# A change to a kernel

A Trainium2 kernel in Tile for eight cores. Each change is traced through the code before it is run; then its result is given, and at the end why.

## The inputs

From the reference program:

~~~python
D_MODEL = 1024
BATCH = 1
SEQ = 1024
DEPTH = 2
GRID_W = 64
N_EVEN = (DEPTH + 1) // 2
N_ODD = DEPTH // 2
EPS = 1e-6
DA_HEADS = 4
DA_HEAD_DIM = 64
DA_WIDTH = DA_HEADS * 2 * DA_HEAD_DIM
Q_BLOCK = 128
T5_BUCKETS = 32
T5_MAX_DIST = 128
LRU_WIDTH = D_MODEL // 2
LRU_BLOCKS = 8
LRU_BLOCK = LRU_WIDTH // LRU_BLOCKS
CONV_W = 4
CONV_PAD = (2, 1)
LRU_C = 8.0
EVEN_IN = 4 * DA_WIDTH + 2 * LRU_WIDTH
EVEN_MIX = DA_WIDTH + LRU_WIDTH
NA_HEADS = 16
NA_HEAD_DIM = 64
NA_WIDTH = NA_HEADS * NA_HEAD_DIM
NA_WIN_R = 8
NA_WIN_C = 16
ODD_IN = 4 * NA_WIDTH
kernel_name = "hybrid_diffattn_rglru_natten_encoder"
_drawn_inputs = setup_float32
def setup_float32(seed: int = 0) -> dict:
    key = jax.random.key(0)
    ks = jax.random.split(key, 24)
    f32 = jnp.float32
    D = D_MODEL
    nrm = lambda k, shape, s: jax.random.normal(k, shape, f32) * s
    a0 = jax.random.uniform(ks[16], (N_EVEN, 2, LRU_WIDTH), f32, 0.9, 0.999)
    p0 = a0 ** (1.0 / LRU_C)
    lru_lambda = jnp.log(p0) - jnp.log1p(-p0)
    return {
        "x": nrm(ks[0], (BATCH, SEQ, D), 1.0),
        "c": nrm(ks[1], (BATCH, D), 1.0),
        "ada_w": nrm(ks[2], (DEPTH, D, 3 * D), 0.5 * D ** -0.5),
        "ada_b": nrm(ks[3], (DEPTH, 3 * D), 0.01),
        "norm_g": 1.0 + nrm(ks[4], (DEPTH, D), 0.02),
        "final_g": 1.0 + nrm(ks[5], (D,), 0.02),
        "t5_table": nrm(ks[6], (DA_HEADS, T5_BUCKETS), 0.5),
        "even_w_in": nrm(ks[7], (N_EVEN, D, EVEN_IN), D ** -0.5),
        "even_w_out": nrm(ks[8], (N_EVEN, EVEN_MIX, D), EVEN_MIX ** -0.5),
        "da_lam": nrm(ks[9], (N_EVEN, 4, DA_HEAD_DIM), 0.1),
        "da_subln_g": 1.0 + nrm(ks[10], (N_EVEN, 2 * DA_HEAD_DIM), 0.02),
        "lru_conv_w": nrm(ks[11], (N_EVEN, CONV_W, LRU_WIDTH), CONV_W ** -0.5),
        "lru_conv_b": nrm(ks[12], (N_EVEN, LRU_WIDTH), 0.01),
        "lru_w_a": nrm(ks[13], (N_EVEN, 2, LRU_BLOCKS, LRU_BLOCK, LRU_BLOCK), LRU_BLOCK ** -0.5),
        "lru_b_a": nrm(ks[14], (N_EVEN, 2, LRU_WIDTH), 0.01),
        "lru_w_x": nrm(ks[15], (N_EVEN, 2, LRU_BLOCKS, LRU_BLOCK, LRU_BLOCK), LRU_BLOCK ** -0.5),
        "lru_b_x": nrm(ks[17], (N_EVEN, 2, LRU_WIDTH), 0.01),
        "lru_lambda": lru_lambda,
        "odd_w_in": nrm(ks[18], (N_ODD, D, ODD_IN), D ** -0.5),
        "odd_w_out": nrm(ks[19], (N_ODD, NA_WIDTH, D), NA_WIDTH ** -0.5),
        "na_rpb": nrm(ks[20], (N_ODD, NA_HEADS, 2 * NA_WIN_R - 1, 2 * NA_WIN_C - 1), 0.3),
    }
def setup_float32(seed=0):
    import zlib
    import numpy as np
    out = dict(_drawn_inputs(seed))
    spreads = {}
    factors = {'norm_g': 5.652,
     't5_table': 6.088,
     'da_lam': 8.0,
     'da_subln_g': 8.0,
     'lru_conv_b': 4.292,
     'lru_b_a': 8.0,
     'lru_b_x': 8.0,
     'na_rpb': 7.455}
    for name, (base, spread) in spreads.items():
        noise = np.random.default_rng([zlib.crc32(name.encode()), seed]).standard_normal(out[name].shape)
        drawn = base * np.exp(spread * noise) if base else spread * noise
        out[name] = __import__('jax').numpy.asarray(drawn.astype(out[name].dtype))
    for name, factor in factors.items():
        out[name] = (out[name] * factor).astype(out[name].dtype)
    return out
def setup_inputs():
    return {k: jnp.asarray(v).astype(jnp.bfloat16) for k, v in setup_float32(0).items()}
~~~

## The kernel

This version passes the check below. Parts that the changes do not touch are left out, as marked.

~~~python
import numpy as np
import ml_dtypes
import concourse.bass as bass
from concourse import mybir
from concourse.libnrt import PhysicalAddress
from concourse.replica_groups import get_dma_mask_from_physical, logical_to_physical_core_id
BF = mybir.dt.bfloat16
HF = mybir.dt.float16
F32 = mybir.dt.float32
A = mybir.AluOpType
AF = mybir.ActivationFunctionType
X = mybir.AxisListType.X
ALL = ("core_a", "core_b", "hbm")
GROUPS = [list(range(8))]
EPS = 1e-6
NEG = -1.0e30
def input_shard_spec():
    return {
        "x": (None, ALL, None),
        "ada_w": (None, None, ALL),
        "ada_b": (None, ALL),
        "lru_conv_w": (None, None, ALL),
# ... lines 23 to 29 left out
def _bucket(rel):
    nb, max_exact = 16, 8
    n = np.abs(rel)
    nf = np.maximum(n, 1).astype(np.float32)
    large = max_exact + (
        np.log(nf / np.float32(max_exact)) / np.float32(np.log(128 / max_exact)) * np.float32(nb - max_exact)
    ).astype(np.int32)
    large = np.minimum(large, nb - 1)
    return np.where(rel > 0, nb, 0) + np.where(n < max_exact, n, large)
# ... lines 39 to 60 left out
def kernel(tc, ins, outs):
    _body(tc, ins, outs, None)
def _body(tc, ins, outs, dbg):
    nc = tc.nc
    with (
        tc.sbuf_pool(name="sb", bufs=1) as sb,
        tc.sbuf_pool(name="wk", bufs=2) as wk,
        tc.psum_pool(name="ps", bufs=2) as ps,
        tc.tile_pool(name="dr", bufs=1, space=bass.MemoryType.DRAM) as dr,
    ):
        E = mybir.EngineType
        with tc.manual_schedule(engines={E.PE, E.Activation}):
            _emit(tc, nc, ins, outs, sb, wk, ps, dr, dbg or (lambda *a: None))
def _emit(tc, nc, ins, outs, sb, wk, ps, dr, dbg):
# ... lines 75 to 78 left out
    SYNC = mybir.DependencyInfo(mybir.DependencyClass.Sync, mybir.DependencyReason.DATA)
    def pp(shape, dt=F32, name="pp"):
        return ps.tile(shape, dt, name=name, tag="pp", bufs=2)
    def ps2(shape, dt=F32, name="S"):
        return ps.tile(shape, dt, name=name, tag="S", bufs=2)
    def ps1(shape, dt=F32, name="PT"):
        return ps.tile(shape, dt, name=name, tag="PT", bufs=2)
    def load(out, in_, gate=None, eng=None):
        d = (eng or nc.sync).dma_start(out=out, in_=in_)
        if gate is not None:
            tc.add_manual_dep(d.ins, gate.ins.name, SYNC)
        return d
    def warm(n):
        w = ps1([128, 512], name="warm")
        for _ in range(n):
            nc.tensor.matmul(w[:], lhsT=onesb[:], rhs=xrow[:, 0:512], start=True, stop=True)
    nc.scalar.preload_act_table_set("exp_and_others")
    xrow = sb.tile([128, 1024], BF, name="xrow")
    load(xrow[:], ins["x"][0])
    vra = sb.tile([30, 128], BF, name="vra")
    vrb = sb.tile([10, 128], BF, name="vrb")
    nc.vector.memset(vrb[:], 0.0)
    wab = sb.tile([128, 2, 128], BF, name="wab")
    nc.vector.memset(wab[:], 0.0)
    load(vra[0:8, :], ins["c"][0].rearrange("(r f) -> r f", f=128), eng=nc.scalar)
    pk = sb.tile([128, 256], HF, name="pk")
# ... lines 105 to 107 left out
    ada0 = sb.tile([128, 8, 384], BF, name="ada0", tag="ada0")
# ... lines 109 to 113 left out
    dalam = sb.tile([128, 4, 64], BF, name="dalam")
# ... lines 115 to 123 left out
    W0 = sb.tile([128, 8, 640], BF, name="W0", tag="W0")
    win0 = ins["even_w_in"][0].rearrange("(k p) (j c) -> p k j c", p=128, c=512)
    def load_w0(j, gate=None):
        load(W0[:, :, j * 128:(j + 1) * 128], win0[:, :, j, bass.ds(h_sp * 128, 128)], gate)
    t5c = sb.tile([32, 1], BF, name="t5c")
    onehot = sb.tile([32, 2048], BF, name="onehot", tag="oh")
# ... lines 130 to 134 left out
    mhalf = sb.tile([128, 8], F32, name="mhalf")
    nc.vector.memset(mhalf[:], -0.5)
    ones = sb.tile([128, 128], HF, name="ones")
    nc.vector.memset(ones[:], 1.0)
    onesb = sb.tile([128, 128], BF, name="onesb")
    nc.vector.memset(onesb[:], 1.0)
    cst = sb.tile([128, 3], F32, name="cst")
# ... lines 142 to 144 left out
    xpad = sb.tile([64, 1027], HF, name="xpad")
    nc.vector.memset(xpad[:, 0:2], 0.0)
    nc.vector.memset(xpad[:, 1026:1027], 0.0)
    RP = 768
    rz = sb.tile([2, RP], BF, name="rz")
    nc.vector.memset(rz[:], 0.0)
    def rstd_col(ssq, n, cols, name):
        ms = wk.tile([128, cols], F32, name=name + "_ms", tag="rs_ms")
        nc.vector.tensor_scalar(ms[:], ssq, 1.0 / n, EPS, A.mult, A.add)
        r = wk.tile([128, cols], F32, name=name, tag="rs_r")
        nc.gpsimd.tensor_tensor(r[:], ms[:], mhalf[:, 0:cols], A.pow)
        return r
    junk = sb.tile([128, 1024], BF, name="junk")
    identb = sb.tile([128, 128], BF, name="identb")
    nc.vector.tensor_copy(identb[:], ident)
    ssq0 = wk.tile([128, 2], F32, name="ssq0")
# ... lines 161 to 165 left out
    junk2 = sb.tile([128, 512], BF, name="junk2")
    nc.vector.tensor_tensor_reduce(junk2[:], xrow[:, 512:1024], xrow[:, 512:1024], 1.0, 0.0, A.mult, A.add,
                                   accum_out=ssq0[:, 1:2])
    sst = wk.tile([128, 1], F32, name="sst")
# ... lines 170 to 173 left out
    vc = sb.tile([128, 30], F32, name="vc")
    nc.vector.tensor_copy(vc[:], pv[:])
    th = wk.tile([128, 8], F32, name="th")
    nc.scalar.activation(th[:], vc[:, 0:8], AF.Tanh, scale=0.5)
    xh = sb.tile([128, 1024], HF, name="xh", tag="xh")
    for q in range(2):
        nc.vector.tensor_scalar(xh[:, q * 512:(q + 1) * 512], xrow[:, q * 512:(q + 1) * 512], r0[:], None, A.mult)
    cact = sb.tile([128, 8, 2], BF, name="cact")
    def c_act():
        nc.vector.scalar_tensor_tensor(th[:], th[:], 1.0, vc[:, 0:8], A.add, A.mult)
        nc.vector.tensor_scalar(th[:], th[:], 0.5, None, A.mult)
        nc.vector.tensor_copy(cact[:, :, 0], th[:])
        nc.vector.tensor_tensor(cact[:, :, 1], th[:], cact[:, :, 0], A.subtract)
    def mods_mm(l, ada):
        pm = (pp if l == 0 else ps1)([128, 3, 2], name="pm")
        for b in range(3):
            for k in range(8):
                nc.tensor.matmul(pm[:, b, :], lhsT=ada[:, k, b * 128:(b + 1) * 128], rhs=cact[:, k, :],
                                 start=(k == 0), stop=(k == 7))
        mod = sb.tile([128, 3], F32, name=f"mod{l}")
        nc.vector.tensor_tensor(mod[:], pm[:, :, 0], vc[:, 24 + 3 * l:27 + 3 * l], A.add)
        nc.vector.tensor_tensor(mod[:], pm[:, :, 1], mod[:], A.add)
        return mod
    def amul_of(l, modall):
        mf = modall[:].rearrange("p a b -> p (a b)")
        amul = sb.tile([128, 8], F32, name=f"amul{l}")
        nc.vector.scalar_tensor_tensor(amul[:], mf[:, 8:16], 1.0, vc[:, 8 + 8 * l:16 + 8 * l], A.add, A.mult)
        return mf, amul
    hs0 = sb.tile([128, 2, 8, 64], HF, name="hs0", tag="hs")
    hT = sb.tile([128, 2, 8, 512], HF, name="hT", tag="hbuf")
    modall0 = sb.tile([128, 8, 3], F32, name="modall0")
    with tc.collective(replica_groups=GROUPS, shared_outs=[hT[:], modall0[:]], sems=3) as cc:
        xps = []
        for q in range(2):
            xp = pp([128, 4, 128], HF, name="xhT")
            for k in range(4):
                kk = 4 * q + k
                nc.tensor.transpose(xp[:, k, :], xh[:, kk * 128:(kk + 1) * 128], ident)
            xps.append(xp)
        for c in range(2):
            for q in range(2):
                dst = hs0[:, c, 4 * q:4 * q + 4, :].rearrange("p k (r t) -> p k r t", r=2)
                src = xps[q][:].rearrange("p k (r c t) -> p c k r t", r=2, c=2)[:, c]
                if q == 0:
                    sent = nc.vector.tensor_copy(dst, src)
                else:
                    nc.scalar.copy(dst, src)
        c_act()
        def bc(c):
            return cc.remote_dma_broadcast_einops(hT[:, c], hs0[:, c].rearrange("p k t -> p (k t)"), remote_sem=cc.sems[c],
                                                  repeat="R p f -> S p R f")
        incs = [bc(0)]
        mod0 = mods_mm(0, ada0)
        inc2 = cc.remote_dma_broadcast_einops(modall0[:], mod0[:], remote_sem=cc.sems[2], repeat="R p f -> S p R f")
        incs.append(bc(1))
        cc.wait_inc(cc.sems[0], incs[0], acquire=[hT[:, 0]])
        cc.wait_inc(cc.sems[2], inc2, acquire=[modall0[:]])
        cc.wait_inc(cc.sems[1], incs[1], acquire=[hT[:, 1]])
    load_w0(0, sent)
    load_w0(3, sent)
    for d in range(2):
        sl = slice(d * 64, (d + 1) * 64)
        load(wab[sl, 0, sl], ins["lru_w_a"][0, d, 0])
        load(wab[sl, 1, sl], ins["lru_w_x"][0, d, 0])
    pvb = ps1([128, 10], BF, name="pvb")
    nc.tensor.transpose(pvb[:], vrb[:], identb[0:10, 0:10])
    vb = sb.tile([128, 10], F32, name="vb")
    nc.vector.tensor_copy(vb[:], pvb[:])
    ls = wk.tile([128, 2], F32, name="ls")
    for d in range(2):
        nc.vector.tensor_tensor_reduce(junk[:, 0:64], dalam[:, 2 * d, :], dalam[:, 2 * d + 1, :], 1.0, 0.0, A.mult, A.add,
                                       accum_out=ls[:, d:d + 1])
    hb = sb.tile([128, 2], F32, name="hb")
    nc.vector.tensor_scalar(hb[:], vb[:, 7:9], 0.5, None, A.mult)
    subl = sb.tile([128, 1], F32, name="subl")
    nc.vector.tensor_scalar(subl[:], vb[:, 0:1], 0.4, None, A.mult)
    dw = sb.tile([64, 4, 64], HF, name="dw")
# ... lines 251 to 253 left out
    le = wk.tile([128, 2], F32, name="le")
    nc.scalar.activation(le[:], ls[:], AF.Exp)
    spa = wk.tile([128, 1], F32, name="spa")
    nc.vector.tensor_scalar(spa[:], vb[:, 9:10], -1.0, None, A.mult)
    nc.vector.tensor_tensor(spa[:], spa[:], vb[:, 9:10], A.min)
    spt = wk.tile([128, 1], F32, name="spt")
    nc.scalar.activation(spt[:], spa[:], AF.Exp)
    spl = wk.tile([128, 1], F32, name="spl")
    nc.scalar.activation(spl[:], spt[:], AF.Ln, bias=cst[:, 0:1])
    nc.scalar.preload_act_table_set("exp_and_others")
    neglam = sb.tile([128, 1], F32, name="neglam")
    nc.vector.scalar_tensor_tensor(neglam[:], le[:, 1:2], -0.2, le[:, 0:1], A.add, A.subtract)
    spm = wk.tile([128, 1], F32, name="spm")
    nc.vector.tensor_scalar(spm[:], vb[:, 9:10], 0.0, None, A.min)
    sp4 = sb.tile([128, 2], F32, name="sp4")
# ... lines 269 to 272 left out
    for q in range(16):
        nc.tensor.matmul(pt5[:, q:q + 1], lhsT=onehot[:, q::16], rhs=t5c[:], start=True, stop=True)
    trow = sb.tile([128, 16], BF, name="trow")
    nc.vector.tensor_copy(trow[:], pt5[:])
    td = dr.tile([1, 2112], BF, name="td")
    load(td[0:1, bass.ds(m_sp * 64, 2048)].rearrange("o (p q) -> (o p) q", q=16), trow[:])
    xTp = ps2([128, 8, 128], BF, name="xTp")
    for k in range(8):
        nc.tensor.transpose(xTp[:, k, :], xrow[:, k * 128:(k + 1) * 128], identb[:])
    xT = sb.tile([128, 8, 128], BF, name="xT")
# ... lines 283 to 286 left out
    def affine(c):
        for k in range(8):
            t = hT[:, c, :, k * 64:(k + 1) * 64]
            aff.append(nc.vector.tensor_scalar(t, t, amul0[:, k:k + 1], mf0[:, k:k + 1], A.mult, A.add))
    def proj(c, wsl, tag=pp):
        p = tag([128, 512], name="pj")
        for k in range(8):
            nc.tensor.matmul(p[:].rearrange("p (r t) -> p r t", t=64), lhsT=W0[:, k, wsl],
                             rhs=hT[:, c, :, k * 64:(k + 1) * 64], start=(k == 0), stop=(k == 7))
        return p
    pid_pe = nc.tensor.partition_id()
    m_pe = pid_pe % 2
    hTm = hT[:].rearrange("p c r (k m t) -> p c r k m t", m=2, t=32)
    def proj_m(c, wsl, tag=pp):
        p = tag([128, 256], name="pj")
        for k in range(8):
            nc.tensor.matmul(p[:].rearrange("p (r t) -> p r t", t=32), lhsT=W0[:, k, wsl],
                             rhs=hTm[:, c, :, k, bass.ds(m_pe, 1), :], start=(k == 0), stop=(k == 7))
        return p
    kT = sb.tile([128, 16, 2, 32], HF, name="kT")
    vT = sb.tile([128, 16, 2, 32], HF, name="vT")
    qT = sb.tile([128, 4, 128], HF, name="qT")
    sga = sb.tile([128, 512], HF, name="sga")
    tga = sb.tile([128, 512], F32, name="tga", tag="tga")
    sgb = sb.tile([128, 16, 2, 32], HF, name="sgb")
    tgb = sb.tile([128, 16, 2, 32], F32, name="tgb", tag="ta")
    def proj_k(c):
        p = proj(c, slice(128, 256))
        nc.scalar.copy(kT[:, :, c, :], p[:].rearrange("p (r t) -> p r t", t=32))
    def proj_v(c):
        p = proj(c, slice(256, 384))
        nc.scalar.copy(vT[:, :, c, :], p[:].rearrange("p (r t) -> p r t", t=32))
    def proj_q(c):
        p = proj_m(c, slice(0, 128))
        nc.vector.tensor_scalar(qT[:, 2 * c:2 * c + 2, ::-1], p[:].rearrange("p (b i) -> p b i", i=128), 0.125, None, A.mult)
    def proj_ga(c):
        sl = slice(c * 256, (c + 1) * 256)
        p = proj_m(c, slice(384, 512))
        nc.scalar.activation(tga[:, sl], p[:], AF.Tanh, scale=0.5)
        nc.vector.scalar_tensor_tensor(sga[:, sl], tga[:, sl], 1.0, p[:], A.add, A.mult)
    def proj_xg(c):
        p = proj(c, slice(512, 640))
        pr = p[:].rearrange("p (r t) -> p r t", t=32)
        nc.vector.tensor_copy(xpad[:, 2:1026].rearrange("p (r c t) -> p r c t", c=2, t=32)[:, :, c, :], pr[0:64])
        nc.scalar.activation(tgb[64:128, :, c, :], pr[64:128], AF.Tanh, scale=0.5)
        nc.vector.scalar_tensor_tensor(sgb[64:128, :, c, :], tgb[64:128, :, c, :], 1.0, pr[64:128], A.add, A.mult)
    st = {}
    def att_S(b):
        tiles = []
        for mm in range(2):
            S = ps2([128, 1024])
            lo, hi = mm * 64, (mm + 1) * 64
            for n in range(2):
                nc.tensor.matmul(S[:, n * 512:(n + 1) * 512], lhsT=qT[lo:hi, b, :],
                                 rhs=kT[lo:hi].rearrange("p a b c -> p (a b c)")[:, n * 512:(n + 1) * 512],
                                 start=True, stop=True)
            tiles.append(S)
        st[b] = dict(S=tiles, nS=[], nmx=[], P=[], sm=[], D=[])
        for mm in range(2):
            nS = wk.tile([128, 1024], F32, name="nS", tag="nS")
            nmx = wk.tile([128, 1], F32, name="nmx", tag="nmx", bufs=6)
            x0 = 544 - 512 * (b % 2) - 32 * (b // 2)
            nc.vector.tensor_tensor_reduce(nS[:], tiles[mm][:], G[:, x0:x0 + 1024], -1.0, 3.0e38, A.add, A.min,
                                           accum_out=nmx[:])
            st[b]["nS"].append(nS)
            st[b]["nmx"].append(nmx)
    def att_exp(b, mm):
        P = wk.tile([128, 1024], HF, name="P", tag="P", bufs=4)
        sm = wk.tile([128, 1], F32, name="sm", tag="sm", bufs=6)
        nc.scalar.activation(P[:], st[b]["nS"][mm][:], AF.Exp, bias=st[b]["nmx"][mm][:], scale=-1.0, accum_out=sm[:])
        rr = wk.tile([128, 1], F32, name="rr", tag="rr", bufs=6)
        dv = nc.vector.reciprocal(rr[:], sm[:])
        D = wk.tile([128, 128], HF, name="D", tag="D", bufs=6)
        eng = nc.vector if b < 2 else nc.gpsimd
        if mm == 0:
            eng.tensor_scalar(D[:], flip, rr[:], None, A.mult)
        else:
            eng.tensor_scalar(D[:], flip, rr[:], neglam[:], A.mult, A.mult)
        st[b]["P"].append(P)
        st[b]["D"].append(D)
        return dv
    def att_PT(b):
        PT = wk.tile([128, 8, 128], HF, name="PTs", tag="PTs", bufs=3)
        for q in range(2):
            pt = ps1([128, 4, 128], name="pt")
            for j in range(4):
                kb = 4 * q + j
                for mm in range(2):
                    nc.tensor.matmul(pt[:, j, :], lhsT=st[b]["P"][mm][:, kb * 128:(kb + 1) * 128], rhs=st[b]["D"][mm][:],
                                     start=(mm == 0), stop=(mm == 1))
            if q == 0:
                nc.scalar.copy(PT[:, 0:4, :], pt[:])
            else:
                nc.vector.tensor_copy(PT[:, 4:8, :], pt[:])
        st[b]["PT"] = PT
    def att_AV(b):
        O = pp([128, 128], name="O")
        for kb in range(8):
            nc.tensor.matmul(O[:], lhsT=st[b]["PT"][:, kb, :], rhs=V[:, kb, :], start=(kb == 0), stop=(kb == 7))
        st[b]["O"] = O
    def att_norm(b):
        O = st[b]["O"]
        osq = wk.tile([128, 128], F32, name="osq")
        oss = wk.tile([128, 1], F32, name="oss")
        nc.vector.tensor_copy(osq[:], O[:])
        nc.vector.tensor_tensor_reduce(junk[:, 0:128], osq[:], osq[:], 1.0, 0.0, A.mult, A.add, accum_out=oss[:])
        rst = rstd_col(oss[:], 128, 1, "ro")
        On = wk.tile([128, 128], HF, name="On")
        nc.scalar.mul(On[:], osq[:], rst[:])
        st[b]["On"] = On
    def att_out(b):
        OT = pp([128, 128], HF, name="OT")
        nc.tensor.transpose(OT[:], st[b]["On"][:], ident)
        c, g = b // 2, b % 2
        nc.vector.scalar_tensor_tensor(asends[c][:, 4 * g:4 * g + 4, :].rearrange("p a b -> p (a b)"), OT[:], subl[:],
                                       sga[:, b * 128:(b + 1) * 128], A.mult, A.mult)
    asends = [sb.tile([128, 8, 32], HF, name=f"asend{c}") for c in range(2)]
    G = sb.tile([128, 1568], BF, name="G")
# ... lines 405 to 407 left out
    rpd = dr.tile([2, RP], BF, name="rpd")
# ... lines 409 to 416 left out
    ada1 = sb.tile([128, 8, 384], BF, name="ada1", tag="ada1")
    load(ada1[:], ins["ada_w"][1].rearrange("(k p) f -> p k f", p=128), gate)
    wo0b = sb.tile([128, 4, 1024], BF, name="wo0b")
    wb_src = ins["even_w_out"][0, 512:1024, :].rearrange("(r two p) f -> two p r f", p=64, two=2)
    load(wo0b[64:128], wb_src[0], gate)
    load(wo0b[0:64], wb_src[1], gate)
    wo0a = sb.tile([128, 4, 1024], BF, name="wo0a", tag="ada0")
    load(wo0a[:], ins["even_w_out"][0, 0:512, :].rearrange("(h p) f -> p h f", p=128), gate)
    G1 = sb.tile([128, 2, 500], BF, name="G1")
    mk = sb.tile([128, 1920], BF, name="mk", tag="oh")
    load(mk[:], mk_d[:, :], gate)
    fgb = sb.tile([128, 512], BF, name="fgb")
# ... lines 429 to 433 left out
    proj_xg(1)
    att_S(0)
    xc = sb.tile([128, 1024], HF, name="xc")
    for n in range(2):
        p = ps1([128, 512], name="pcv")
        for j in range(4):
# ... lines 440 to 444 left out
            nc.tensor.matmul(p[64:128, :], lhsT=dw[:, j, :], rhs=rev, start=(j == 0), stop=(j == 3))
        nc.scalar.activation(xc[:, n * 512:(n + 1) * 512], p[:], AF.Identity, bias=vb[:, 1:2])
    ta = sb.tile([128, 1024], F32, name="ta", tag="ta")
    tx = sb.tile([128, 1024], F32, name="tx", tag="tx")
    for n in range(2):
        sl = slice(n * 512, (n + 1) * 512)
        p = ps1([128, 512], name="pz")
        nc.tensor.matmul(p[:], lhsT=wab[:, 0, :], rhs=xc[:, sl], start=True, stop=True)
        nc.scalar.activation(ta[:, sl], p[:], AF.Tanh, bias=hb[:, 0:1], scale=0.5)
        p = ps1([128, 512], name="pz")
        nc.tensor.matmul(p[:], lhsT=wab[:, 1, :], rhs=xc[:, sl], start=True, stop=True)
        nc.scalar.activation(tx[:, sl], p[:], AF.Tanh, bias=hb[:, 1:2], scale=0.5)
        if n == 0:
            proj_ga(0)
    proj_q(1)
    att_S(1)
    att_exp(0, 0)
    att_exp(0, 1)
    aa = sb.tile([128, 1024], F32, name="aa", tag="aa")
    nc.scalar.activation(aa[:], ta[:], AF.Exp, bias=sp4[:, 0:1], scale=sp4[:, 0:1])
    a2 = sb.tile([128, 1024], F32, name="a2", tag="sq")
    nc.vector.scalar_tensor_tensor(a2[:], aa[:], 0.9999999, aa[:], A.min, A.mult)
    uu = sb.tile([128, 1024], F32, name="uu", tag="uu")
    nc.gpsimd.tensor_scalar(tx[:], tx[:], 1.0, None, A.add)
    nc.gpsimd.tensor_tensor(uu[:], tx[:], xc[:], A.mult)
    mu = sb.tile([128, 1024], F32, name="mu", tag="mu")
    proj_ga(1)
    nc.scalar.preload_act_table_set("natural_log_exp_and_others")
    att_PT(0)
    proj_v(0)
    att_exp(1, 0)
    att_exp(1, 1)
    att_S(2)
    nc.scalar.activation(mu[:], a2[:], AF.Ln, bias=cst[:, 0:1], scale=-1.0)
    nc.scalar.activation(mu[:], mu[:], AF.Exp, bias=cst[:, 1:2], scale=0.5)
    proj_v(1)
    mod1 = mods_mm(1, ada1)
    V = sb.tile([128, 8, 128], HF, name="V")
    vp = ps1([128, 8, 128], HF, name="vp")
    vTf = vT[:].rearrange("p a b c -> p (a b c)")
    for r in range(8):
        nc.tensor.transpose(vp[:, r, :], vTf[:, r * 128:(r + 1) * 128], ident)
    nc.vector.tensor_copy(V[:], vp[:])
    att_exp(2, 0)
    att_exp(2, 1)
    nc.vector.tensor_tensor(uu[:], uu[:], mu[:], A.mult)
    hh = sb.tile([128, 1024], HF, name="hh")
    nc.vector.tensor_tensor_scan(hh[:], aa[:], uu[:], 0.0, A.mult, A.add)
    att_AV(0)
    att_norm(0)
    att_PT(1)
    att_S(3)
    att_AV(1)
    att_norm(1)
    bsend = sb.tile([128, 1024], HF, name="bsend")
    mixb = sb.tile([128, 8, 128], HF, name="mixb")
    mixas = [sb.tile([128, 8, 32], HF, name=f"mixa{c}") for c in range(2)]
    modall1 = sb.tile([128, 8, 3], F32, name="modall1")
    mixc = sb.tile([128, 4, 128], HF, name="mixc")
    W1 = sb.tile([128, 8, 4, 128], BF, name="W1", tag="ada1")
    win1 = ins["odd_w_in"][0].rearrange("(k p) (j c) -> p k j c", p=128, c=1024)
    x1T = sb.tile([128, 2, 8, 64], F32, name="x1T", tag="sq")
    x1b = sb.tile([128, 2, 8, 64], HF, name="x1b", tag="xh")
    hs1 = sb.tile([128, 2, 8, 64], HF, name="hs1", tag="hs")
    h1 = sb.tile([128, 2, 8, 512], HF, name="h1", tag="hbuf")
    wo1 = []
    Bm = [[[None] * 3 for _ in range(2)] for _ in range(2)]
    def mask(hh_, rh, ty):
        c0, w = ((8, 24), (0, 32), (0, 24))[ty]
        mo = rh * 960 + (0, 288, 672)[ty]
        bt = sb.tile([128, 12, w], BF, name=f"bm{hh_}{rh}{ty}")
        y0 = 124 - 124 * rh + c0
        src = G1[:, hh_, y0:y0 + 372 - 31 + w]
        src = bass.AP(src.tensor, src.offset, [src.ap[0], [31, 12], [1, w]])
        nc.vector.tensor_tensor(bt[:], src, mk[:, mo:mo + 12 * w].rearrange("p (a b) -> p a b", b=w), A.add)
        Bm[hh_][rh][ty] = bt
    dg = sb.tile([128, 8, 128], HF, name="dg", tag="xh2")
    gb = sb.tile([128, 1024], BF, name="gb")
    def gate1():
        for n in range(2):
            p = ps1([128, 512], name="pg")
            nc.tensor.matmul(p[:], lhsT=ones[:], rhs=dg[:, 4 * n:4 * n + 4, :].rearrange("p a b -> p (a b)"),
                             start=True, stop=True)
            nc.scalar.copy(gb[:, n * 512:(n + 1) * 512], p[:])
    def lru_tail():
        for n in range(2):
            p = pp([128, 512], name="ph")
            nc.tensor.matmul(p[64:128, :], lhsT=ident[:, 0:64], rhs=hh[:, n * 512:(n + 1) * 512], start=True, stop=False)
            s0 = 1023 - n * 512
            src = hh[:, s0 - 511:s0 + 1]
            rev = bass.AP(src.tensor, src.offset + 511, [src.ap[0], [-1, 512]])
            nc.tensor.matmul(p[64:128, :], lhsT=ident[:, 64:128], rhs=rev, start=False, stop=True)
            nc.vector.tensor_tensor(bsend[64:128, n * 512:(n + 1) * 512], p[64:128, :],
                                           sgb[64:128].rearrange("p a b c -> p (a b c)")[:, n * 512:(n + 1) * 512], A.mult)
    with tc.collective(replica_groups=GROUPS, shared_outs=[mixb[64:128], mixas[0][:], mixas[1][:], modall1[:], h1[:]],
                       sems=6) as cc:
        att_PT(2)
        att_exp(3, 0)
        lru_tail()
        inc = cc.remote_dma_broadcast_einops(mixb[64:128], bsend[64:128].rearrange("p (s f) -> p s f", s=8),
                                             remote_sem=cc.sems[0], rearrange="R p S f -> S p R f")
        cc.wait_inc(cc.sems[0], inc, acquire=[mixb[64:128]])
        mb_src = mixb[64:128].rearrange("p (r two) f -> p two r f", two=2)
        load(mixc[0:64], mb_src[:, 1])
        nc.gpsimd.tensor_copy(mixc[64:128], mb_src[:, 0])
        mixcv = mixc[:].rearrange("p r (a c t) -> p r c a t", a=2, c=2)
        def send_a(c):
            i = cc.remote_dma_broadcast_einops(mixas[c][:], asends[c][:], remote_sem=cc.sems[1 + c], rearrange="R p S f -> S p R f")
            cc.wait_inc(cc.sems[1 + c], i, acquire=[mixas[c][:]])
        ys = {}
        def l0_mm(c, part):
            if part == 0:
                ys[c] = [pp([128, 4, 64], name="yT") for _ in range(2)]
                for blk in range(8):
                    for r in range(4):
                        nc.tensor.matmul(ys[c][blk // 4][:, blk % 4, :].rearrange("p (a t) -> p a t", a=2),
                                         lhsT=wo0b[:, r, blk * 128:(blk + 1) * 128], rhs=mixcv[:, r, c],
                                         start=(blk % 4 == 0 and r == 0), stop=False, skip_group_check=True)
                return
            for blk in range(8):
                y = ys[c][blk // 4][:, blk % 4, :]
                for h in range(4):
                    nc.tensor.matmul(y, lhsT=wo0a[:, h, blk * 128:(blk + 1) * 128],
                                     rhs=mixas[c][:, 2 * h:2 * h + 2, :].rearrange("p a b -> p (a b)"),
                                     start=False, stop=(h == 3), skip_group_check=True)
            for blk in range(8):
                y = ys[c][blk // 4][:, blk % 4, :]
                nc.vector.scalar_tensor_tensor(x1T[:, c, blk, :].rearrange("p (a t) -> p a t", a=2),
                                               y.rearrange("p (a t) -> p a t", a=2), mf0[:, 16 + blk:17 + blk],
                                               xT[:, blk, :].rearrange("p (a c t) -> p c a t", a=2, c=2)[:, c], A.mult, A.add)
        sqss = {}
        def l0_sq(c):
            sqss[c] = wk.tile([128, 8, 64], BF, name="sqs")
            for q in range(2):
                nc.scalar.activation(sqss[c][:, 4 * q:4 * q + 4], x1T[:, c, 4 * q:4 * q + 4], AF.Square)
        def l0_fin(c):
            pss = ps1([128, 64], name="pss")
            for blk in range(8):
                nc.tensor.matmul(pss[:], lhsT=onesb[:], rhs=sqss[c][:, blk, :], start=(blk == 0), stop=(blk == 7))
            rb = wk.tile([128, 64], F32, name="rb")
            nc.scalar.activation(rb[:], pss[:], AF.Ln, bias=cst[:, 2:3], scale=1.0 / 1024)
            nc.scalar.activation(rb[:], rb[:], AF.Exp, scale=-0.5)
            for k in range(8):
                last = nc.vector.scalar_tensor_tensor(hs1[:, c, k, :], x1T[:, c, k, :], amul1[:, k:k + 1], rb[:], A.mult, A.mult)
            i = cc.remote_dma_broadcast_einops(h1[:, c], hs1[:, c].rearrange("p k t -> p (k t)"), remote_sem=cc.sems[4 + c],
                                               repeat="R p f -> S p R f")
            cc.wait_inc(cc.sems[4 + c], i, acquire=[h1[:, c]])
            return last
        inc2 = cc.remote_dma_broadcast_einops(modall1[:], mod1[:], remote_sem=cc.sems[3], repeat="R p f -> S p R f")
        cc.wait_inc(cc.sems[3], inc2, acquire=[modall1[:]])
        att_out(0)
        att_out(1)
        send_a(0)
        dbg("asend0", asends[0][:])
        dlast = att_exp(3, 1)
        with tc.issue_after(dlast.ins):
            for ty in range(2):
                for rh in range(2):
                    mask(0, rh, ty)
                    mask(1, rh, ty)
        att_AV(2)
        att_norm(2)
        att_PT(3)
        mf1, amul1 = amul_of(1, modall1)
        for k in range(8):
            nc.gpsimd.tensor_scalar(dg[:, k, :], ident, mf1[:, 16 + k:17 + k], None, A.mult)
        for j in (1, 0, 2, 3):
            load(W1[:, :, j, :], win1[:, :, j, bass.ds(pid_sp * 128, 128)])
        wo1h = []
        for q, t in enumerate(("W0", "wo1b")):
            w = sb.tile([128, 4, 1024], BF, name=f"wo1{q}", tag=t)
            load(w[:], ins["odd_w_out"][0, q * 512:(q + 1) * 512, :].rearrange("(r p) f -> p r f", p=128), gate)
            wo1h.append(w)
        wo1 = [wo1h[r // 4][:, r % 4, :] for r in range(8)]
        l0_mm(0, 0)
        l0_mm(0, 1)
        att_AV(3)
        att_norm(3)
        att_out(2)
        l0_sq(0)
        att_out(3)
        send_a(1)
        l0_fin(0)
        gate1()
        l0_mm(1, 0)
        l0_mm(1, 1)
        l0_sq(1)
        fin = l0_fin(1)
        dbg("asend1", asends[1][:])
        dbg("bsend", bsend[64:128])
        dbg("x1T", x1T[:])
    nc.scalar.preload_act_table_set("exp_and_others")
    sh1 = sb.tile([128, 8, 2], HF, name="sh1")
# ... lines 638 to 644 left out
    bj = sb.tile([128, 6], F32, name="bj")
    nc.vector.tensor_copy(bj[:, 0:4], pb[:, :, 0])
    nc.vector.tensor_tensor(bj[:, 0:4], pb[:, :, 1], bj[:, 0:4], A.add)
    nc.vector.tensor_scalar(bj[:, 4:5], bj[:, 0:1], 0.125, None, A.mult)
    nc.vector.tensor_scalar(bj[:, 5:6], bj[:, 3:4], 0.5, None, A.mult)
    q1 = sb.tile([128, 4, 256], HF, name="q1")
    k1 = sb.tile([128, 16, 2, 32], HF, name="k1")
    v1 = sb.tile([128, 16, 2, 32], HF, name="v1")
    sg1 = sb.tile([128, 16, 2, 32], HF, name="sg1")
    tg1 = sb.tile([128, 16, 2, 32], HF, name="tg1", tag="tx")
    def proj1(c, j):
        p = pp([128, 512], name="pj1")
        for k in range(8):
            nc.tensor.matmul(p[:].rearrange("p (r t) -> p r t", t=64), lhsT=W1[:, k, j, :],
                             rhs=h1[:, c, :, k * 64:(k + 1) * 64], start=(k == 0), stop=(k == 7))
        pr = p[:].rearrange("p (r t) -> p r t", t=32)
        if j == 0:
            q1b = q1[:]
            q1r = bass.AP(q1b.tensor, q1b.offset + 512 * c + 255, [q1b.ap[0], [-16, 16], [256, 2], [-1, 16]])
            nc.scalar.activation(q1r, pr.rearrange("p r (b t) -> p r b t", t=16), AF.Identity, bias=bj[:, 4:5], scale=0.125)
        elif j == 1:
            nc.scalar.activation(k1[:, :, c, :], pr, AF.Identity, bias=bj[:, 1:2])
        elif j == 2:
            nc.vector.tensor_scalar(v1[:, :, c, :], pr, bj[:, 2:3], None, A.add)
        else:
            zg = wk.tile([128, 16, 32], HF, name="zg", bufs=1)
            nc.vector.tensor_scalar(zg[:], pr, bj[:, 3:4], None, A.add)
            nc.scalar.activation(tg1[:, :, c, :], zg[:], AF.Tanh, scale=0.5)
            nc.vector.scalar_tensor_tensor(sg1[:, :, c, :], tg1[:, :, c, :], 1.0, zg[:], A.add, A.mult)
    k1g = k1[:].rearrange("p r c t -> p r (c t)")
    v1g = v1[:].rearrange("p r c t -> p r (c t)")
    sg1g = sg1[:].rearrange("p r c t -> p r (c t)")
    dbg("q1", q1[:])
    wins = [(0, 24), (8, 32), (24, 32), (40, 24)]
    tiles = [(rh, cb) for cb in range(4) for rh in range(2)]
    nsends = [sb.tile([128, 16, 32], HF, name=f"nsend{c}") for c in range(2)]
    V1 = sb.tile([128, 16, 128], HF, name="V1", tag="aa")
    s1 = {}
    def na_S(i):
        rh, cb = tiles[i]
        w0, w = wins[cb]
        S = ps2([128, 2, 512], name="S1")
        for hd in range(2):
            lo, hi = hd * 64, (hd + 1) * 64
            nc.tensor.matmul(S[:, hd, 0:12 * w], lhsT=q1[lo:hi, cb, (1 - rh) * 128:(2 - rh) * 128],
                             rhs=k1g[lo:hi, 4 * rh:4 * rh + 12, w0:w0 + w], start=True, stop=True)
        s1[i] = dict(S=S, P=[], D=[])
    def na_soft(i):
        rh, cb = tiles[i]
        n = 12 * wins[cb][1]
        ty = (0, 1, 1, 2)[cb]
        S = s1[i]["S"]
        nS = wk.tile([128, 2, 384], F32, name="nS1", tag="nS")
        P = wk.tile([128, 2, 384], HF, name="P1", tag="P", bufs=4)
        for hd in range(2):
            nmx = wk.tile([128, 1], F32, name="nmx1", tag="nmx", bufs=6)
            nc.vector.tensor_tensor_reduce(nS[:, hd, 0:n], S[:, hd, 0:n], Bm[hd][rh][ty][:].rearrange("p a b -> p (a b)"),
                                           -1.0, 3.0e38, A.add, A.min, accum_out=nmx[:])
            sm = wk.tile([128, 1], F32, name="sm1", tag="sm", bufs=6)
            nc.scalar.activation(P[:, hd, 0:n], nS[:, hd, 0:n], AF.Exp, bias=nmx[:], scale=-1.0, accum_out=sm[:])
            rr = wk.tile([128, 1], F32, name="rr1", tag="rr", bufs=6)
            nc.vector.reciprocal(rr[:], sm[:])
            D = wk.tile([128, 128], HF, name="D1", tag="D", bufs=6)
            nc.gpsimd.tensor_scalar(D[:], flip, rr[:], 0.5, A.mult, A.mult)
            s1[i]["P"].append(P[:, hd])
            s1[i]["D"].append(D)
    def na_PT(i):
        rh, cb = tiles[i]
        ck = 4 * wins[cb][1]
        s1[i]["PT"] = []
        for hd in range(2):
            pt = ps1([128, 3, 128], name="pt1")
            for j in range(3):
                nc.tensor.matmul(pt[0:ck, j, :], lhsT=s1[i]["P"][hd][:, j * ck:(j + 1) * ck], rhs=s1[i]["D"][hd][:],
                                 start=True, stop=True)
            PT = wk.tile([128, 3, 128], HF, name="PT1", tag="PTs", bufs=3)
            if hd == 0:
                nc.scalar.copy(PT[0:ck], pt[0:ck])
            else:
                nc.vector.tensor_copy(PT[0:ck], pt[0:ck])
            s1[i]["PT"].append(PT)
    def na_AV(i):
        rh, cb = tiles[i]
        ck = 4 * wins[cb][1]
        O = pp([128, 128], name="O1")
        for hd in range(2):
            lo, hi = hd * 64, (hd + 1) * 64
            for j in range(3):
                nc.tensor.matmul(O[lo:hi, :], lhsT=V1[0:ck, cb * 4 + rh + j, lo:hi], rhs=s1[i]["PT"][hd][0:ck, j, :],
                                 start=(j == 0), stop=(j == 2))
        cc0 = 16 * (cb % 2)
        nc.vector.tensor_tensor(nsends[cb // 2][:, 8 * rh:8 * rh + 8, cc0:cc0 + 16], O[:].rearrange("p (r c) -> p r c", c=16),
                                sg1g[:, 8 * rh:8 * rh + 8, 16 * cb:16 * cb + 16], A.mult)
    def v_rows(cb):
        w0, w = wins[cb]
        vw = sb.tile([128, 16, w], HF, name=f"vw{cb}")
        nc.vector.tensor_copy(vw[:], v1g[:, :, w0:w0 + w])
        vps = pp([128, 4, 128], HF, name="vps")
        for rg in range(4):
            nc.tensor.transpose(vps[0:4 * w, rg, :], vw[:, 4 * rg:4 * rg + 4, :].rearrange("p a b -> p (a b)"), ident)
        nc.scalar.copy(V1[0:4 * w, cb * 4:cb * 4 + 4, :], vps[0:4 * w])
# ... lines 746 to 775 left out
    pair = sb.tile([128, 128], F32, name="pair")
    for n in range(2):
        nc.vector.tensor_tensor(pair[:, 64 * n:64 * n + 64], ident[:, 0:64], ident[:, 64:128], A.add)
    mixns = [sb.tile([128, 8, 64], HF, name=f"mixn{c}") for c in range(2)]
    every = sb.tile([128, 2, 8, 512], BF, name="every", tag="hbuf")
    obs = [sb.tile([128, 512], BF, name=f"ob{c}") for c in range(2)]
    ov = outs[0][0].rearrange("(r a c t) (n f) -> c n a t r f", r=8, a=2, c=2, n=2)
    with tc.collective(replica_groups=GROUPS, shared_outs=[mixns[0][:], mixns[1][:], every[:]], sems=4) as cc:
        def send_n(c):
            i = cc.remote_dma_broadcast_einops(mixns[c][:], nsends[c][:].rearrange("p (s a) c -> p s (a c)", s=8),
                                               remote_sem=cc.sems[c], rearrange="R p S f -> S p R f")
            cc.wait_inc(cc.sems[c], i, acquire=[mixns[c][:]])
        def out_res(c, p2):
            for n in range(2):
                for j in range(4):
                    nc.tensor.matmul(p2[64 * n:64 * n + 64, j * 128:(j + 1) * 128], lhsT=x1b[:, c, 4 * n + j, :], rhs=ident,
                                     start=(j == 0), stop=False, skip_group_check=True)
        def out_mm(c, p2, rs):
            for r in rs:
                for n in range(2):
                    nc.tensor.matmul(p2[64 * n:64 * n + 64, :], lhsT=mixns[c][:, r, :], rhs=wo1[r][:, n * 512:(n + 1) * 512],
                                     start=False, stop=(r == 7), skip_group_check=True)
        def out_norm(c, p2):
            fs = wk.tile([128, 1], F32, name="fs")
            nc.scalar.activation(junk[:, 0:512], p2[:], AF.Square, accum_out=fs[:])
            pf = ps1([128, 1], name="pf")
            nc.tensor.matmul(pf[:], lhsT=pair[:], rhs=fs[:], start=True, stop=True)
            rf = wk.tile([128, 1], F32, name="rf")
            nc.scalar.activation(rf[:], pf[:], AF.Ln, bias=cst[:, 2:3], scale=1.0 / 1024)
            nc.scalar.activation(rf[:], rf[:], AF.Exp, scale=-0.5)
            nc.vector.scalar_tensor_tensor(obs[c][:], p2[:], rf[:], fgb[:], A.mult, A.mult)
        def gather():
            for arm in tc.SwitchCoreId([mybir.EngineType.Pool]):
# ... lines 809 to 816 left out
                if r == 0:
                    for c in range(2):
                        cc.wait_inc(cc.sems[2 + c], sum(bin(m).count("1") for m in masks), acquire=[every[:, c]])
        def store(c):
            with tc.If(pid_sp == 0):
                for q in range(4):
                    n, a = q // 2, q % 2
                    nc.sync.dma_start(out=ov[c, n, a], in_=every[32 * q:32 * q + 32, c])
# ... lines 825 to 853 left out
        p2s.append(ps2([128, 512], name="p2"))
# ... lines 855 to 865 left out
~~~

## The check

Each version is built for the chip and then run in the instruction-level simulator with its race detector on. The run must end, and the outputs must be finite and agree with the reference within bounds. A version can fail by a data race, a semaphore race, a deadlock, NaN or inf, wrong values, a read of memory that it has not written, or a refusal by the build. The simulator fills memory that was never written with NaN and refuses most reads of bytes that still belong to an earlier tile. Tile gives a tile its slot at its first write; tiles of one tag take their slots in the order in which the code first writes them, while other ready work may be reordered; a deadlock over slots is found when the kernel is built.

## Change 1, to the kernel above

~~~diff
--- before.py
+++ after.py
@@ -319,9 +319,14 @@
     def proj_q(c):
         p = proj_m(c, slice(0, 128))
         nc.vector.tensor_scalar(qT[:, 2 * c:2 * c + 2, ::-1], p[:].rearrange("p (b i) -> p b i", i=128), 0.125, None, A.mult)
-    def proj_ga(c):
+    gap = {}
+    def proj_ga(c, tail=True):
+        gap[c] = proj_m(c, slice(384, 512))
+        if tail:
+            proj_ga_tail(c)
+    def proj_ga_tail(c):
         sl = slice(c * 256, (c + 1) * 256)
-        p = proj_m(c, slice(384, 512))
+        p = gap[c]
         nc.scalar.activation(tga[:, sl], p[:], AF.Tanh, scale=0.5)
         nc.vector.scalar_tensor_tensor(sga[:, sl], tga[:, sl], 1.0, p[:], A.add, A.mult)
     def proj_xg(c):
@@ -357,7 +362,7 @@
         rr = wk.tile([128, 1], F32, name="rr", tag="rr", bufs=6)
         dv = nc.vector.reciprocal(rr[:], sm[:])
         D = wk.tile([128, 128], HF, name="D", tag="D", bufs=6)
-        eng = nc.vector if b < 2 else nc.gpsimd
+        eng = nc.vector
         if mm == 0:
             eng.tensor_scalar(D[:], flip, rr[:], None, A.mult)
         else:
@@ -377,8 +382,9 @@
             if q == 0:
                 nc.scalar.copy(PT[:, 0:4, :], pt[:])
             else:
-                nc.vector.tensor_copy(PT[:, 4:8, :], pt[:])
+                ev = nc.vector.tensor_copy(PT[:, 4:8, :], pt[:])
         st[b]["PT"] = PT
+        return ev
     def att_AV(b):
         O = pp([128, 128], name="O")
         for kb in range(8):
@@ -388,11 +394,17 @@
         O = st[b]["O"]
         osq = wk.tile([128, 128], F32, name="osq")
         oss = wk.tile([128, 1], F32, name="oss")
-        nc.vector.tensor_copy(osq[:], O[:])
-        nc.vector.tensor_tensor_reduce(junk[:, 0:128], osq[:], osq[:], 1.0, 0.0, A.mult, A.add, accum_out=oss[:])
-        rst = rstd_col(oss[:], 128, 1, "ro")
         On = wk.tile([128, 128], HF, name="On")
-        nc.scalar.mul(On[:], osq[:], rst[:])
+        if b < 2:
+            nc.vector.tensor_copy(osq[:], O[:])
+            nc.vector.tensor_tensor_reduce(junk[:, 0:128], osq[:], osq[:], 1.0, 0.0, A.mult, A.add, accum_out=oss[:])
+            rst = rstd_col(oss[:], 128, 1, "ro")
+            nc.scalar.mul(On[:], osq[:], rst[:])
+        else:
+            nc.scalar.activation(osq[:], O[:], AF.Square, accum_out=oss[:])
+            nc.scalar.activation(oss[:], oss[:], AF.Ln, bias=cst[:, 2:3], scale=1.0 / 128)
+            nc.scalar.activation(oss[:], oss[:], AF.Exp, scale=-0.5)
+            nc.scalar.mul(On[:], O[:], oss[:])
         st[b]["On"] = On
     def att_out(b):
         OT = pp([128, 128], HF, name="OT")
@@ -468,33 +480,35 @@
     nc.gpsimd.tensor_scalar(tx[:], tx[:], 1.0, None, A.add)
     nc.gpsimd.tensor_tensor(uu[:], tx[:], xc[:], A.mult)
     mu = sb.tile([128, 1024], F32, name="mu", tag="mu")
-    proj_ga(1)
+    proj_ga(1, False)
+    att_exp(1, 0)
+    proj_ga_tail(1)
+    proj_v(0)
+    att_S(2)
+    att_exp(1, 1)
     nc.scalar.preload_act_table_set("natural_log_exp_and_others")
+    proj_v(1)
     att_PT(0)
-    proj_v(0)
-    att_exp(1, 0)
-    att_exp(1, 1)
-    att_S(2)
     nc.scalar.activation(mu[:], a2[:], AF.Ln, bias=cst[:, 0:1], scale=-1.0)
     nc.scalar.activation(mu[:], mu[:], AF.Exp, bias=cst[:, 1:2], scale=0.5)
-    proj_v(1)
-    mod1 = mods_mm(1, ada1)
     V = sb.tile([128, 8, 128], HF, name="V")
     vp = ps1([128, 8, 128], HF, name="vp")
     vTf = vT[:].rearrange("p a b c -> p (a b c)")
     for r in range(8):
         nc.tensor.transpose(vp[:, r, :], vTf[:, r * 128:(r + 1) * 128], ident)
     nc.vector.tensor_copy(V[:], vp[:])
+    mod1 = mods_mm(1, ada1)
     att_exp(2, 0)
+    att_PT(1)
     att_exp(2, 1)
+    att_AV(0)
+    att_S(3)
     nc.vector.tensor_tensor(uu[:], uu[:], mu[:], A.mult)
     hh = sb.tile([128, 1024], HF, name="hh")
     nc.vector.tensor_tensor_scan(hh[:], aa[:], uu[:], 0.0, A.mult, A.add)
-    att_AV(0)
     att_norm(0)
-    att_PT(1)
-    att_S(3)
     att_AV(1)
+    att_exp(3, 0)
     att_norm(1)
     bsend = sb.tile([128, 1024], HF, name="bsend")
     mixb = sb.tile([128, 8, 128], HF, name="mixb")
@@ -538,35 +552,27 @@
                                            sgb[64:128].rearrange("p a b c -> p (a b c)")[:, n * 512:(n + 1) * 512], A.mult)
     with tc.collective(replica_groups=GROUPS, shared_outs=[mixb[64:128], mixas[0][:], mixas[1][:], modall1[:], h1[:]],
                        sems=6) as cc:
-        att_PT(2)
-        att_exp(3, 0)
-        lru_tail()
-        inc = cc.remote_dma_broadcast_einops(mixb[64:128], bsend[64:128].rearrange("p (s f) -> p s f", s=8),
-                                             remote_sem=cc.sems[0], rearrange="R p S f -> S p R f")
-        cc.wait_inc(cc.sems[0], inc, acquire=[mixb[64:128]])
-        mb_src = mixb[64:128].rearrange("p (r two) f -> p two r f", two=2)
-        load(mixc[0:64], mb_src[:, 1])
-        nc.gpsimd.tensor_copy(mixc[64:128], mb_src[:, 0])
-        mixcv = mixc[:].rearrange("p r (a c t) -> p r c a t", a=2, c=2)
         def send_a(c):
             i = cc.remote_dma_broadcast_einops(mixas[c][:], asends[c][:], remote_sem=cc.sems[1 + c], rearrange="R p S f -> S p R f")
             cc.wait_inc(cc.sems[1 + c], i, acquire=[mixas[c][:]])
         ys = {}
-        def l0_mm(c, part):
-            if part == 0:
-                ys[c] = [pp([128, 4, 64], name="yT") for _ in range(2)]
-                for blk in range(8):
-                    for r in range(4):
-                        nc.tensor.matmul(ys[c][blk // 4][:, blk % 4, :].rearrange("p (a t) -> p a t", a=2),
-                                         lhsT=wo0b[:, r, blk * 128:(blk + 1) * 128], rhs=mixcv[:, r, c],
-                                         start=(blk % 4 == 0 and r == 0), stop=False, skip_group_check=True)
-                return
+        def l0_mm(c, part, first):
+            if part == first:
+                yt = ps2([128, 2, 512], name="yT")
+                ys[c] = [yt[:, n, 0:256].rearrange("p (b t) -> p b t", t=64) for n in range(2)]
             for blk in range(8):
                 y = ys[c][blk // 4][:, blk % 4, :]
-                for h in range(4):
-                    nc.tensor.matmul(y, lhsT=wo0a[:, h, blk * 128:(blk + 1) * 128],
-                                     rhs=mixas[c][:, 2 * h:2 * h + 2, :].rearrange("p a b -> p (a b)"),
-                                     start=False, stop=(h == 3), skip_group_check=True)
+                for r in range(4):
+                    one = dict(start=(part == first and blk % 4 == 0 and r == 0), stop=(part != first and r == 3),
+                               skip_group_check=True)
+                    if part == 0:
+                        nc.tensor.matmul(y.rearrange("p (a t) -> p a t", a=2), lhsT=wo0b[:, r, blk * 128:(blk + 1) * 128],
+                                         rhs=mixcv[:, r, c], **one)
+                    else:
+                        nc.tensor.matmul(y, lhsT=wo0a[:, r, blk * 128:(blk + 1) * 128],
+                                         rhs=mixas[c][:, 2 * r:2 * r + 2, :].rearrange("p a b -> p (a b)"), **one)
+            if part == first:
+                return
             for blk in range(8):
                 y = ys[c][blk // 4][:, blk % 4, :]
                 nc.vector.scalar_tensor_tensor(x1T[:, c, blk, :].rearrange("p (a t) -> p a t", a=2),
@@ -592,19 +598,27 @@
             return last
         inc2 = cc.remote_dma_broadcast_einops(modall1[:], mod1[:], remote_sem=cc.sems[3], repeat="R p f -> S p R f")
         cc.wait_inc(cc.sems[3], inc2, acquire=[modall1[:]])
+        att_PT(2)
         att_out(0)
         att_out(1)
         send_a(0)
-        dbg("asend0", asends[0][:])
-        dlast = att_exp(3, 1)
+        att_exp(3, 1)
+        att_AV(2)
+        att_norm(2)
+        lru_tail()
+        inc = cc.remote_dma_broadcast_einops(mixb[64:128], bsend[64:128].rearrange("p (s f) -> p s f", s=8),
+                                             remote_sem=cc.sems[0], rearrange="R p S f -> S p R f")
+        cc.wait_inc(cc.sems[0], inc, acquire=[mixb[64:128]])
+        mb_src = mixb[64:128].rearrange("p (r two) f -> p two r f", two=2)
+        load(mixc[0:64], mb_src[:, 1])
+        nc.gpsimd.tensor_copy(mixc[64:128], mb_src[:, 0])
+        mixcv = mixc[:].rearrange("p r (a c t) -> p r c a t", a=2, c=2)
+        dlast = att_PT(3)
         with tc.issue_after(dlast.ins):
             for ty in range(2):
                 for rh in range(2):
                     mask(0, rh, ty)
                     mask(1, rh, ty)
-        att_AV(2)
-        att_norm(2)
-        att_PT(3)
         mf1, amul1 = amul_of(1, modall1)
         for k in range(8):
             nc.gpsimd.tensor_scalar(dg[:, k, :], ident, mf1[:, 16 + k:17 + k], None, A.mult)
@@ -616,18 +630,18 @@
             load(w[:], ins["odd_w_out"][0, q * 512:(q + 1) * 512, :].rearrange("(r p) f -> p r f", p=128), gate)
             wo1h.append(w)
         wo1 = [wo1h[r // 4][:, r % 4, :] for r in range(8)]
-        l0_mm(0, 0)
-        l0_mm(0, 1)
+        att_out(2)
         att_AV(3)
         att_norm(3)
-        att_out(2)
-        l0_sq(0)
+        l0_mm(0, 1, 1)
         att_out(3)
         send_a(1)
+        l0_mm(0, 0, 1)
+        l0_sq(0)
         l0_fin(0)
         gate1()
-        l0_mm(1, 0)
-        l0_mm(1, 1)
+        l0_mm(1, 0, 0)
+        l0_mm(1, 1, 0)
         l0_sq(1)
         fin = l0_fin(1)
         dbg("asend1", asends[1][:])
~~~

### Trace

1. Hunks in diff order:
   - `proj_ga` is split into matmul and `proj_ga_tail`, with the PSUM tile kept in `gap` (tag `pp`).
   - `att_exp` writes `D` on the Vector engine for every `b`.
   - `att_PT` returns its q=1 evacuation.
   - `att_norm` for b>=2 runs on ScalarE with Square, Ln, Exp, mul (`osq`, `oss`, `On`).
   - The middle section reorders `att_exp`, `att_S`, `att_PT`, `proj_v`, `mods_mm`.
   - `l0_mm` takes its PSUM from tag `S` instead of `pp`, with a selectable first part.
   - In the collective, `lru_tail` and the `mixb` broadcast move later and masks are issued after `att_PT(3)`.
   - The final calls are reordered.

2. PSUM budget. `pp` is 2 x 1 bank, `S` is 2 x 2 banks (1024 fp32 = 4096 B), `PT` is 2 x 1 bank: 8 banks. The new `yT` tile `[128, 2, 512]` fp32 is also 4096 B, so no tag grows. `ys[c][n] = yt[:, n, 0:256]` puts each half in its own bank, and 4 x 64 = 256 columns fits.

3. Does the split `proj_ga(1)` hold a `pp` slot across its successor's need? `pp` order: ga(1), v(0), v(1), O(0), O(1). v(1)'s matmuls need ga(1)'s slot, free after the ScalarE Tanh and the Vector multiply of `proj_ga_tail(1)`, or v(0)'s, free after its ScalarE copy. ScalarE's order is exp(1,0), that Tanh, copy v(0), exp(1,1), copy v(1), none of which needs a later PE matmul. The Tanh also precedes the preload of the log/exp set, so it still finds its table. `sga[:, 256:512]` is written before `att_out(2)` reads it.

4. Tag `S` and tag `nS` (2 slots). `att_S(2)` needs the reductions of `att_S(1)`; their `nS` slots come from exp(0,0) and exp(0,1), both earlier on ScalarE. The reductions of `att_S(2)` need exp(1,0) and exp(1,1). exp(1,1) stands after `att_S(2)` in the code, but it reads only `nS` of block 1, so PE is not awaited in a circle. `att_S(3)` needs the reductions of block 2, whose slots are free after exp(1,1). Its own `nS` slots free after exp(2,0) and exp(2,1). Closed.

5. Tag `P` (4 slots). exp(2,0) and exp(2,1) reuse `P` of block 0, free after `att_PT(0)`, earlier on PE. exp(3,0) is now before the collective and needs `P(1,0)`, freed by `att_PT(1)`, also earlier. That PT needs `PT`-tag slots: the sequence is PT(0)q0, PT(0)q1, `vp`, `pm`, PT(1)q0, PT(1)q1. `vp` waits on a ScalarE copy placed before Ln; `pm` on the Vector copy; the last two on the `V` copy and the `mod` adds. All can run. `D` has 6 slots: D(3,0) reuses D(0,0), dead after PT(0). `PTs` has 3: PT(3) reuses PT(0), dead after `att_AV(0)`.

6. Are moved reads fed? `vp` transposes read all of `vT`; `proj_v(0)` and `proj_v(1)` both precede them. `att_AV(0)` follows the `V` copy, `att_exp(3, 0)` follows `att_S(3)`. `mod1` is written before its broadcast, and `ada1`'s reader still precedes the `W1` load that reuses the tag.

7. `att_norm` for b=2,3. Square reads PSUM `O` and fills `oss` through `accum_out`; Ln uses `scale=1.0 / 128` and `cst[:, 2:3]`, the column that `l0_fin` uses where EPS belongs in its rstd. Its initialising lines are left out, so the value rests on that printed use. Exp with -0.5 gives the inverse root, and `nc.scalar.mul(On[:], O[:], oss[:])` matches the old product. The Trainium skill, in "ScalarE: Activation LUTs", names a set holding exp and ln together and calls cheap functions filler of every set; square carries the 1-ULP budget of the cheap ones. Reading oss straight after an accumulator output on one engine is a hazard only without a semaphore; these are tiles whose dependencies the framework tracks and synchronises.

8. Slots of that norm: `osq`, `oss`, `On` have 2 each. On(2) needs On(0), read by the transpose of `att_out(0)`, which precedes `att_AV(2)` on PE. On(3) needs On(1), read in `att_out(1)`. Neither waits on a later ScalarE instruction.

9. `pp` in the collective: OT(0), OT(1), O(2), ph0, ph1, OT(2), O(3), OT(3). ph1 needs the slot of O(2), released by the ScalarE mul, or that of ph0, released by its Vector product. ScalarE reaches it after the PT(2) copy and exp(3,1), both fed by earlier PE work. OT(2) needs the Vector product of ph0 or of ph1; O(3) needs one more slot released, by the other product or by OT(2)'s; OT(3) finds O(3)'s slot free once the ScalarE mul has written On(3). PE does not close a loop.

10. Accumulation in `l0_mm(0, 1, 1)`. At blk=0, r=0 `start` is true, clearing bank 0's bits; blk=1, r=0 has `start` false and lands on clear bits, so it overwrites; r=1..3 add. blk=4, r=0 starts bank 1; blk=7, r=3 has `stop` false. The function returns. Then `l0_mm(0, 0, 1)` has `start` false everywhere, adds, and stops at r=3. Between them only `att_out(3)` writes PSUM from PE, in `pp`. For c=1, first=0: part 0 starts and part 1 stops. This is the idiom that "PSUM — Partial Sum Buffer" in the Trainium skill allows: one bit-clearing matmul in the bank, other groups on disjoint columns. The view `(a t)` with t=32 orders columns as the plain view does, so both parts hit the same elements.

11. Names: part 1 first reads `mixas[0]`, acquired in `send_a(0)`, and `wo0a`. `mixcv` is bound before `l0_mm(0, 0, 1)`. yt(0) and yt(1) reuse the `S` slots of block 3, freed by its reductions; exp(2,*) freed their `nS`.

12. Could the cores wait on each other in a ring? Sends now run modall1, mixas0, mixb, mixas1, h1. Each semaphore index (3, 1, 0, 2, 4, 5) still has one broadcast and one wait. asend0 needs norm(0), norm(1) and `sga`; none needs mixb. mixb needs only `hh` and `sgb`; `att_out(3)` on PE follows `l0_mm(0, 1, 1)`, which waits for mixas0 only, and every core sends that earlier. `h1` reuses the `hbuf` of `hT`, whose last readers are `proj_v(0)` and `proj_v(1)`, before the collective.

13. Masks: `issue_after(dlast.ins)` now anchors on a Vector copy from `att_PT(3)`; nothing leading to it reads a `Bm` tile, so no cycle. `D` on Vector takes `rr` and `neglam`, both fp32 pointer scalars and so of the same dtype, as "VectorE: DVE Perf Modes" asks of two in one instruction. SBUF does not grow.

14. Forecast: no fault found. The riskiest new access is the late part-0 accumulation into `yT`, closed by the `start=(part == first and blk % 4 == 0 and r == 0)` flag. Next is the earlier `att_exp(3, 0)`, closed by `att_PT(1)` standing before it on PE. Residual risk lies in slot ordering and the omitted lines.

Verdict before the run: it passes the check (chance of passing: 87 in 100).

### Result

The version passed the check.

## Why change 1 passed

A near version deadlocked:

~~~text
concourse.bass_interp.DeadlockException: Deadlock detected!
Tile OT_939 (needed by I-940, InstMatmult from kernel.py::411) is waiting for a slot of tag 'pp' of pool 'ps' (bufs=2); all of that tag's slots are held by yT_905, yT_906.
If the tiles on a line above must be live at the same time, raise bufs= for their tag or give some of them another tag.
Core 0, ins I-941, InstTensorScalarPtr from kernel.py::413 deadlocked waiting for instruction I-940, InstMatmult from kernel.py::411 to complete in instruction I-941
[cut]
~~~

From that version to this one:

~~~diff
--- before.py
+++ after.py
@@ -559,5 +559,6 @@
         def l0_mm(c, part, first):
             if part == first:
-                ys[c] = [pp([128, 4, 64], name="yT") for _ in range(2)]
+                yt = ps2([128, 2, 512], name="yT")
+                ys[c] = [yt[:, n, 0:256].rearrange("p (b t) -> p b t", t=64) for n in range(2)]
             for blk in range(8):
                 y = ys[c][blk // 4][:, blk % 4, :]
~~~

The tightest place is the span in which `yT` is only half summed. PE runs `l0_mm(0, 1, 1)`, then the transpose of `att_out(3)`, then `l0_mm(0, 0, 1)`. The half sums are read and released only by the `x1T` operations after the second part. `att_out(3)` needs a `pp` slot for `OT`, and that tag has `bufs=2`.

In this version `yt = ps2([128, 2, 512], name="yT")` puts both halves in one slot of tag `S`. Block 3's reductions release the old `S` tiles, and `OT` finds a free `pp` slot, since the ScalarE mul of `att_norm(3)` that writes its input has released O(3)'s.

The near version allocated two `pp` tiles instead. Its message says `OT_939` waits for tag `pp`, "held by yT_905, yT_906". Only `att_out` makes a tile named `OT`, and `att_out(3)` is the only call of it after the `yT` tiles are first written, so I-940 is its transpose and I-941 the multiply that reads it. PE is manually scheduled, so the matmuls that would let `yT` be released stand behind that transpose. The deciding rule comes from the message: tiles live together need enough slots of their tag.

The move also keeps the sums sound: each half, 4 x 64 = 256 columns, has its own bank, with one `start` per bank and disjoint columns. By the PSUM page of the Trainium skill, the later groups find cleared bits and overwrite, then add.

The trace in hindsight. The forecast was right. Step 9 decided it, with steps 10 and 11: it lists the `pp` users as OT(0), OT(1), O(2), ph0, ph1, OT(2), O(3), OT(3), with no `yT` among them, and step 11 finds free `S` slots. The trace did not say that `yT` in `pp` would block `OT(3)`; step 14 ranked the accumulation above that slot risk. Step 7 rested on the left-out lines of `cst` and on an inference that Square shares the log/exp set. The pass settles, for the simulator, slot order and the ring of sends, and shows that `cst[:, 2:3]` gives values within bounds, though not that it holds exactly EPS; timing on a chip is not run.

To carry over. When a PSUM accumulation is split so that other matmuls run between its parts on a manually scheduled PE, count the slots of its tag over the whole open span, and check that every tile first written in between still finds one.
